# Two-layer transformer with attention, layer norm and a convolved gated feed-forward

A Trainium2 kernel in raw Bass, and a series of changes to it. Each change is traced through the code, then its result is given.

The kernel runs two layers of attention and gated feed-forward on one core, with a separate instruction stream for each engine and every cross-engine order made by semaphore counts. Weights arrive step by step in `w_raw`; ScalarE writes a rounded head into `w_hi`, Pool or VectorE writes the remainder into `w_lo`, and TensorE sums three products of heads and remainders in PSUM. In the up projection, NW = 20 steps each replace eight block products by seven, some of them taken on token mixtures T1 to T4 or on weight sums, and VectorE combines the seven results. ScalarE and VectorE then apply the convolution taps and SiLU, and Pool multiplies gate by value into `h_all`. `Half.at` adds a per-layer offset to each count, so one semaphore per name serves both layers.

## The inputs

The reference program's inputs, by name, type and shape:

~~~text
x: float32 [1, 512, 1024]
w_qkv_ab: float32 [1, 1024, 3072]
w_o_ab: float32 [1, 1024, 1024]
w_qkv_c: float32 [1, 1024, 3072]
w_o_c: float32 [1, 1024, 1024]
ln_mix_g: float32 [2, 1024]
ln_mix_b: float32 [2, 1024]
w_up: float32 [2, 1024, 5632]
conv_w: float32 [2, 3, 5632]
conv_b: float32 [2, 5632]
w_down: float32 [2, 2816, 1024]
ln_ffn_g: float32 [2, 1024]
ln_ffn_b: float32 [2, 1024]
~~~

## The kernel

This version passes the check below. Parts that the changes do not touch are left out, as marked.

~~~python
from contextlib import ExitStack
from itertools import chain
import concourse.bass as bass
from concourse import mybir
F32 = mybir.dt.float32
F32R = mybir.dt.float32r
ACT = mybir.ActivationFunctionType
ALU = mybir.AluOpType
P = 128
S, D, DEPTH = 512, 1024, 2
F = ((8 * D // 3 + 127) // 128) * 128
KD = D // P
KF = F // P
NT = S // P
HALF = D // 2
NPOS = 8
ALPHA = (2 * DEPTH) ** 0.25
EPS = 1e-5
SB_SCALE = 128 ** -0.5
MOBA_SCALE = 64 ** -0.5
FORBID = 1e30
UNIT = D
N_V, N_QK, N_O, N_UP, N_DN = KD // 2, NPOS, KD // 2, KF, KF // 2
AT_V = 1
AT_QK = N_V
AT_O = AT_QK + N_QK
AT_UP = AT_O + N_O
AT_DN = AT_UP + N_UP
PER_LAYER = AT_DN + N_DN
STEPS = DEPTH * PER_LAYER
AHEAD = (AT_UP, PER_LAYER, PER_LAYER + AT_UP)
def slot(c):
    return 2 if c in AHEAD else (c - sum(a < c for a in AHEAD)) % 2
EARLY = (24, 12)
FIRST = 2
NW = KF - FIRST
Q = 4 * P
TOK = S // 2
W11, SUM_Q, SUM_2, W22, SUM_1, W12, SUM_4 = range(7)
HEADS = (W11, SUM_Q, W22, SUM_2, SUM_1, W12, SUM_4)
T3, T2, T4, T1 = range(4)
def whole(c):
    return c - NW * ((c >= AT_DN) + (c >= PER_LAYER + AT_DN))
WARM = (20, 5)
def build(nc, x_in, w_stream, ident_in, rope_in, mask_in, tri_in, conv_in, ln_in, out):
    ctx = ExitStack()
    with ctx:
        def sb(name, shape, dt=F32, stack=ctx):
            return stack.enter_context(nc.sbuf_tensor(name, shape, dt))
        def sem(name):
            return ctx.enter_context(nc.semaphore(name))
        bank = [ctx.enter_context(nc.psum_tensor(f"bank{b}", [P, 512], F32)) for b in range(8)]
# ... lines 53 to 88 left out
            with ExitStack() as od:
                soft = [sb(f"soft{s}", [P, S], stack=od) for s in range(2)]
                tri = sb("tri", [P, P], stack=od)
        with ExitStack() as st:
            h_all = sb("h_all", [P, KF, S], stack=st)
            cg, cv, sig = ([sb(f"{n}0", [P, S], stack=st)] for n in ("cg", "cv", "sig"))
            sb("below_second", [P, S], stack=st)
            for n, tiles in (("cg", cg), ("cv", cv), ("sig", sig)):
                tiles.append(sb(f"{n}1", [P, S], stack=st))
            for_gates = sb("for_gates", [P, 2, TOK], stack=st)
            with_sixth, with_seventh = (sb(n, [P, TOK], stack=st) for n in ("with_sixth", "with_seventh"))
        with ExitStack() as st:
            sb("below_x_raw", [P, KF - 4, S], stack=st)
            x_raw = sb("x_raw", [P, 2, KD, P], stack=st)
        with ExitStack() as st:
            sb("below_ln", [P, KF, S], stack=st)
            ln_mul = sb("ln_mul", [P, D], stack=st)
            ln_junk = sb("ln_junk", [P, D], stack=st)
            with ExitStack() as last:
                ln_mul1 = sb("ln_mul1", [P, D], stack=last)
# ... lines 109 to 124 left out
        def product(i, t):
            if i == 2 * DEPTH - 1 and t % 2:
                return ln_mul1[:, :]
            return ln_mul[:, :]
        def tap(l, tile, k):
            return conv[:, bass.ds((tile + l * 2 * KF) * 4 + k, 1)]
        class Phase:
            def __init__(self, tag, names):
                self.by = {n: sem(f"{tag}_{n}") for n in names.split()}
            def __getitem__(self, n):
                return self.by[n]
        N_LAST = Phase("n", "scaled shifted")
        V = [Phase(f"v{l}", "rows act dve") for l in range(DEPTH)]
        both = "q_mm q_ok k_ok s_mm p_ok t_mm tev_a tev_v v_pos pv ot_hi ot_lo "
        A = [Phase("a0", both + "q_cp k_cp q_sw k_sw q_m k_m s_rd ex rc p_ok1"),
             Phase("a1", both + "zm ab e1 ln sp sc rr")]
        N = [Phase(f"n{i}", "rows sum mean sq lv y0 va nt mulg xn") for i in range(2 * DEPTH)]
        T = [Phase(f"t{i}", "mm hi lo") for i in range(2 * DEPTH)]
        class Half(Phase):
            each = {"x": 2, "tc": 2, "ts": 8, "th": 8, "tl_v": 4, "tl_p": 4, "a6": NW, "s": 2 * NW, "hi": 7 * NW,
                    "lo_p": 5 * NW, "lo_v": 2 * NW, "p": 6 * NW, "cp": NW, "cb": 5 * NW, "g_mm": FIRST, "cg": KF, "cv": KF, "g1": KF, "gc": KF,
                    "sg": KF, "v1": KF, "vc": KF, "h": KF}
            def __init__(self, by, l):
                self.by, self.l = by, l
            def at(self, n, count):
                return self.by[n], self.l * self.each[n] + count
        both_halves = {n: sem(f"w_{n}") for n in Half.each}
        U = W = [Half(both_halves, l) for l in range(DEPTH)]
        qs_full = [sem(f"qs_full{s}") for s in range(2)]
        qs_sum = [sem(f"qs_sum{s}") for s in range(2)]
        DN = [Phase(f"d{l}", "a_hi a_lo") for l in range(DEPTH)]
        block = ctx.enter_context(nc.Block())
        def turn_bank(j, dense):
            return 4 + j % 2 if dense else 4
        def filled(c, it):
            return 16 * (c // 2 + it + 1)
        def summed(l, c, it=0):
            return 16 * (l * NW // 2 + c // 2 + it + 1)
        def operand(l, e):
            return (slot(l * PER_LAYER + AT_UP + FIRST) + e // 4) % 2, slice(e % 4 * Q, (e % 4 + 1) * Q)
        @block.sync
        def _(sp):
            sp.dma_start(w_raw[0][:, 0:UNIT], w_stream[0, :, 0:UNIT]).then_inc(first_full, 16)
            for t in range(NT):
                sp.dma_start(x[:, t, :], x_in[t * P:(t + 1) * P, :]).then_inc(x_full[t], 16)
                if t == 1:
                    sp.dma_start(w_raw[0][:, UNIT:2 * UNIT], w_stream[0, :, UNIT:2 * UNIT])\
                        .then_inc(raw_full[0], 16)
            sp.dma_start(w_raw[1][:, :], w_stream[1]).then_inc(raw_full[1], 16)
            sp.dma_start(rope[:, :, :], rope_in).then_inc(even_full, 16)
            sp.dma_start(masks[:, :, :], mask_in).then_inc(even_full, 16)
            def load(c, it=0):
                sp.wait_ge(lo_ready, 2 * (c + 2 * it) - 2)
                sp.dma_start(w_raw[c % 2][:, :], w_stream[c + 2 * it]).then_inc(raw_full[c % 2], 16)
            def load_after(c):
                l, m = (c - 2) // PER_LAYER, (c - 2) % PER_LAYER - AT_UP - FIRST
                if 0 <= m < NW:
                    sp.wait_ge(*W[l].at("lo_p", 5 * m + 5))
                else:
                    sp.wait_ge(lo_ready, 2 * whole(c - 2) + 2)
                l, m = c // PER_LAYER, c % PER_LAYER - AT_UP - FIRST
                if 0 <= m < NW:
                    sp.dma_start(w_raw[c % 2][:, 0:3 * Q], w_stream[c, :, 0:3 * Q]).then_inc(raw_full[c % 2], 16)
                    if m == 0:
                        sp.wait_ge(N[2 * l]["xn"], NT)
# ... lines 190 to 193 left out
            def swap(dst, src, copied, swapped, i):
                sp.wait_ge(copied, i + 1)
                for n in range(2):
                    sp.dma_start(dst[n::2, :], src[1 - n::2, :]).then_inc(swapped, 16)
            def swaps(i):
                swap(qs, qc, A[0]["q_cp"], A[0]["q_sw"], i)
                swap(ks, kc, A[0]["k_cp"], A[0]["k_sw"], i)
# ... lines 201 to 225 left out
        def _(pool):
            def rest(c, it=0):
                s = c % 2
                for u in range(2):
                    pool.wait_ge(hi_ready, 2 * (whole(c) + 2 * it) + u + 1)
                    part = slice(u * UNIT, (u + 1) * UNIT)
                    pool.tensor_tensor(w_lo[slot(c)][:, part], w_raw[s][:, part],
                                       w_hi[slot(c)][:, part].bitcast(F32), ALU.subtract).then_inc(lo_ready, 1)
# ... lines 234 to 241 left out
            for l in range(DEPTH):
# ... lines 243 to 250 left out
                def position(j, it, dense):
                    pool.wait_ge(w_used, b + AT_QK + 2 * it + j + 1)
                    pool.tensor_copy(v_pos[j % 2][:, :, :], v_all[:, :, bass.ds((2 * it + j) * P, P)])\
                        .then_inc(A[l]["v_pos"], 1)
# ... lines 255 to 267 left out
                def token_sum(j):
                    pool.wait_ge(T[2 * l + 1]["lo"], 2 * j + 2)
                    pool.tensor_tensor(x_raw[:, j, :, :], xt_hi[:, :, j * P:(j + 1) * P].bitcast(F32),
                                       xt_lo[:, :, j * P:(j + 1) * P].bitcast(F32), ALU.add).then_inc(w["x"], 1)
                def t_rest(row, j, seen):
                    part = slice(j * P, (j + 1) * P)
                    pool.wait_ge(*w.at("th", seen))
                    pool.tensor_tensor(t_lo[:, row, :, part], t_raw[:, row, :, part],
                                       t_hi[:, row, :, part].bitcast(F32), ALU.subtract).then_inc(w["tl_p"], 1)
                def add_weights(m):
                    s = m % 2
                    pool.wait_ge(qs_full[s], 2 * summed(l, m))
                    pool.dma_start(qs_raw[s][:, :, :],
                                   w_stream[b + AT_UP + FIRST + m, :, 0:4 * Q]
                                   .rearrange("p (a b q) -> p a b q", a=2, b=2)[:, :, 0, :],
                                   accum_op=ALU.add).then_inc(qs_sum[s], 16)
                def w_rest(m, e, src):
                    s, part = operand(l, e)
                    pool.wait_ge(*w.at("hi", 7 * m + HEADS.index(e) + 1))
                    pool.tensor_tensor(w_lo[s][:, part], src, w_hi[s][:, part].bitcast(F32),
                                       ALU.subtract).then_inc(w["lo_p"], 1)
                def gate(f):
                    pool.wait_ge(*u.at("sg", f + 1))
                    pool.wait_ge(*u.at("vc", f + 1))
                    pool.tensor_tensor(h_all[:, f, :], sig[f % 2][:, :], cv[f % 2][:, :],
                                       ALU.mult).then_inc(u["h"], 1)
                token_sum(0)
                token_sum(1)
                add_weights(0)
                for j in range(2):
                    t_rest(T3, j, 4 * j + 1)
                    t_rest(T4, j, 4 * j + 4)
                for m in range(NW):
                    raw = w_raw[(b + AT_UP + FIRST + m) % 2]
                    w_rest(m, W11, raw[:, 0:Q])
                    w_rest(m, SUM_Q, qs_raw[m % 2][:, 0, :])
                    gate(m)
                    if m + 1 < NW:
                        add_weights(m + 1)
                    w_rest(m, W22, raw[:, 2 * Q:3 * Q])
                    w_rest(m, SUM_1, qs_raw[m % 2][:, 1, :])
                    w_rest(m, W12, raw[:, Q:2 * Q])
                gate(KF - 2)
                rest(b + AT_DN)
                gate(KF - 1)
                for c in range(b + AT_DN + 1, b + PER_LAYER):
                    rest(c)
            for t in range(2):
                pool.wait_ge(N_LAST["scaled"], t + 1)
                pool.tensor_tensor(x[:, t, :], x[:, t, :], shift[:, :], ALU.add).then_inc(N_LAST["shifted"], 1)
        @block.scalar
        def _(act):
            def heads(c, it=0, used=True):
                act.wait_ge(raw_full[c % 2], filled(c, it))
                if used:
                    act.wait_ge(w_used, c + 2 * it - 1)
                act.activation(w_hi[slot(c)][:, :], w_raw[c % 2][:, :], ACT.Copy).then_inc(hi_ready, 2)
            def load_gain(i):
                for row, dst in ((0, gain), (1, shift)):
                    act.dma_start(dst[:, :], ln_in[i, row:row + 1, :].broadcast_to([P, D])).then_inc(gb_full, 16)
            def xt_heads(i, t):
                act.wait_ge(T[i]["mm"], t + 1)
                for g in range(2):
                    act.activation(xt_hi[:, 4 * g:4 * g + 4, t * P:(t + 1) * P],
                                   bank[2 * t + g][:, :].rearrange("p (k q) -> p k q", k=4),
                                   ACT.Copy).then_inc(T[i]["hi"], 1)
            def norm_stats(i, t):
                n = N[i]
# ... lines 336 to 342 left out
                act.activation(stat[:, t, 5:6], stat[:, t, 4:5], ACT.Exp, scale=-0.5).then_inc(n["y0"], 1)
            def values(l):
                for t in range(NT):
                    if t < NT - 1:
                        act.wait_ge(V[l]["rows"], t + 1)
                    else:
                        act.wait_ge(w_used, l * PER_LAYER + AT_QK + 1)
                    act.activation(v_all[:, t, 0:HALF], bank[2 * t][:, :], ACT.Copy).then_inc(V[l]["act"], 1)
            def turn_out(a, j, g, dense):
                act.wait_ge(a["t_mm"], g + 1)
                act.activation(probs_t[0][:, 0:j + 1, j * P:(j + 1) * P],
                               bank[turn_bank(j, dense)][:, 0:(j + 1) * P].rearrange("p (k q) -> p k q", q=P),
                               ACT.Copy).then_inc(a["tev_a"], 1)
            def out_heads(a, i, slot):
                act.wait_ge(a["pv"], i + 1)
                act.activation(a_hi[:, bass.ds(i, 1), :],
                               bank[6 + slot][:, :].rearrange("p (a q) -> p a q", a=1),
                               ACT.Copy).then_inc(a["ot_hi"], 1)
            def even_body(b, c, it, dense, before):
                a = A[0]
                i = c + 2 * it
                def exps(qi):
                    L = (qi + 1) * P
# ... lines 366 to 370 left out
                def divide(qi):
                    e = probs[1][qi % 2][:, 0:(qi + 1) * P]
                    act.wait_ge(a["rc"], 8 * i + 2 * qi + 2)
                    act.activation(e, e, ACT.Copy, scale=sm[:, 1, qi % 2, 2:3]).then_inc(a["p_ok1"], 1)
                def turned(qi):
                    act.wait_ge(a["t_mm"], 4 * i + qi + 1)
                    act.activation(probs_t[1][:, 0:qi + 1, qi * P:(qi + 1) * P],
                                   bank[5][:, 0:(qi + 1) * P].rearrange("p (k q) -> p k q", q=P),
                                   ACT.Copy).then_inc(a["tev_a"], 1)
# ... lines 380 to 408 left out
                def weight_part(j):
                    g, L = 4 * i + j, (j + 1) * P
                    act.wait_ge(a["rr"], g + 1)
                    act.activation(probs[0][j % 2][:, 0:L], probs[0][j % 2][:, 0:L], ACT.Exp).then_inc(a["p_ok"], 1)
# ... lines 413 to 445 left out
            for l in range(DEPTH):
# ... lines 447 to 475 left out
                for i, after in ((2 * l, b + AT_O + 4), (2 * l + 1, b + PER_LAYER)):
                    if i % 2:
                        def chunk_heads(c, it=0, used=True):
                            j = c + 2 * it
                            act.wait_ge(*U[l].at("h", 2 * j + 2))
                            if used:
                                act.wait_ge(w_used, b + AT_DN + j - 1)
                            act.activation(a_hi[:, 2 * (c % 2):2 * (c % 2) + 2, :],
                                           h_all[:, bass.ds(2 * j, 2), :], ACT.Copy).then_inc(DN[l]["a_hi"], 1)
                        def gate_in(f, par):
                            act.activation(cg[par][:, :], bank[2 * par][:, :], ACT.Identity,
                                           bias=tap(l, f, 3), scale=tap(l, f, 2)).then_inc(u["cg"], 1)
                        def value_in(f, par):
                            act.activation(cv[par][:, :], bank[2 * par + 1][:, :], ACT.Identity,
                                           bias=tap(l, f + KF, 3),
                                           scale=tap(l, f + KF, 2)).then_inc(u["cv"], 1)
                        def silu(f, par):
                            act.wait_ge(*u.at("gc", f + 1))
                            act.activation(sig[par][:, :], cg[par][:, :], ACT.Silu).then_inc(u["sg"], 1)
                        def t_head(row, j, src, seen):
                            act.wait_ge(*w.at("ts", seen))
                            act.activation(t_hi[:, row, :, j * P:(j + 1) * P], src, ACT.Copy).then_inc(w["th"], 1)
                        def w_head(e, src):
                            s, part = operand(l, e)
                            act.activation(w_hi[s][:, part], src, ACT.Copy).then_inc(w["hi"], 1)
                        def freed(m, e):
                            if e == SUM_4:
                                act.wait_ge(w_used, b + AT_UP + FIRST + m)
                            else:
                                act.wait_ge(*w.at("p", 6 * (m - 1) + e + 1))
                        def keep_first(n, again=True):
                            act.wait_ge(*w.at("p", 6 * n + 1))
                            if again:
                                act.wait_ge(*w.at("cb", 5 * n))
                            act.activation(for_gates[:, 0, :], bank[4][:, 0:TOK], ACT.Copy).then_inc(w["cp"], 1)
                        def value_combined(n, par):
                            act.wait_ge(*w.at("cb", 5 * n + 4))
                            act.wait_ge(*u.at("h", n + FIRST - 1))
                            value_in(n + FIRST, par)
                        def gate_combined(n, par):
                            act.wait_ge(*w.at("cb", 5 * n + 5))
                            gate_in(n + FIRST, par)
                        def up_body(c, it, first=False, again=True):
                            m, par = c + 2 * it, c % 2
                            raw, q_s = w_raw[(b + AT_UP + FIRST + c) % 2], qs_raw[par]
                            if not first:
                                keep_first(m - 1, again)
                                freed(m, W11)
                            act.wait_ge(raw_full[(b + AT_UP + FIRST + c) % 2], filled(b + AT_UP + FIRST + c, it))
                            w_head(W11, raw[:, 0:Q])
                            if first:
                                act.wait_ge(*w.at("tl_v", 4))
                            else:
                                act.wait_ge(*w.at("lo_v", 2 * m - 1))
                            act.activation(bank[6][:, :], raw[:, 0:Q], ACT.Copy).then_inc(w["a6"], 1)
                            act.wait_ge(qs_sum[par], summed(l, c, it))
                            if not first:
                                freed(m, SUM_Q)
                            w_head(SUM_Q, q_s[:, 0, :])
                            silu(m, par)
                            if not first:
                                freed(m, W22)
                            w_head(W22, raw[:, 2 * Q:3 * Q])
                            act.wait_ge(*w.at("s", 2 * m + 2))
                            w_head(SUM_2, bank[6][:, :])
                            if first:
                                act.wait_ge(*u.at("g_mm", 2))
                                gate_in(1, 1)
                                act.wait_ge(w_used, b + AT_UP + 2)
                            else:
                                freed(m, SUM_1)
                            w_head(SUM_1, q_s[:, 1, :])
                            if first:
                                value_in(1, 1)
                            else:
                                value_combined(m - 1, 1 - par)
                                freed(m, W12)
                            w_head(W12, raw[:, Q:2 * Q])
                            if not first:
                                freed(m, SUM_4)
                            w_head(SUM_4, bank[7][:, :])
                            if not first:
                                gate_combined(m - 1, 1 - par)
                        act.preload_act_table(ACT.Silu)
                        act.wait_ge(conv_full, 16)
                        for j in range(2):
                            act.wait_ge(T[i]["lo"], 2 * j + 5)
                            act.activation(t_raw[:, T3, :, j * P:(j + 1) * P],
                                           bank[4 + 2 * j][:, :].rearrange("p (k q) -> p k q", k=4),
                                           ACT.Copy).then_inc(w["tc"], 1)
                        for j in range(2):
                            part = slice(j * P, (j + 1) * P)
                            high = bank[5 + 2 * j][:, :].rearrange("p (k q) -> p k q", k=4)
# ... lines 569 to 571 left out
                            t_head(T4, j, t_raw[:, T4, :, part], 4 * j + 4)
                        act.wait_ge(*u.at("g_mm", 1))
                        gate_in(0, 0)
                        act.wait_ge(w_used, b + AT_UP + 1)
                        value_in(0, 0)
                        up_body(0, 0, True)
# ... lines 578 to 582 left out
                        keep_first(last)
                        silu(KF - 2, 0)
                        down_first = b + AT_DN
                        act.wait_ge(raw_full[down_first % 2], filled(down_first, 0))
                        for g in range(2):
                            act.wait_ge(*w.at("p", 6 * last + 2 * g + 2))
                            part = slice(g * UNIT, (g + 1) * UNIT)
                            act.activation(w_hi[slot(down_first)][:, part], w_raw[down_first % 2][:, part],
                                           ACT.Copy).then_inc(hi_ready, 1)
                        chunk_heads(0, used=False)
                        value_combined(last, 1)
                        act.wait_ge(*w.at("lo_p", 5 * NW))
                        load_gain(i)
                        gate_combined(last, 1)
                        silu(KF - 1, 1)
                        act.wait_ge(w_used, down_first)
                        heads(down_first + 1, used=False)
                        act.preload_act_table_set("natural_log_exp_and_others")
                        chunk_heads(1, used=False)
                        chunk_heads(2)
                        heads(b + AT_DN + 2)
                        with act.Fori(0, 4) as it:
                            for j in (1, 2):
                                heads(b + AT_DN + 2 + j, it)
                                chunk_heads(j + 2, it)
                        if l < DEPTH - 1:
                            heads(after, used=False)
                    if i == 2 * DEPTH - 1:
                        def scaled(t):
                            act.wait_ge(N[i]["nt"], 2 * t + 2)
                            act.wait_ge(N[i]["mulg"], t + 1)
                            act.activation(x[:, t, :], product(i, t), ACT.Copy,
                                           scale=stat[:, t, 8:9]).then_inc(N_LAST["scaled"], 1)
# ... lines 616 to 621 left out
                    else:
# ... lines 623 to 626 left out
                        norm_stats(i, 2)
                        act.wait_ge(w_used, after - 1)
                        heads(after + 1, used=False)
                        norm_stats(i, 3)
                        xt_heads(i + 1, 2)
                        xt_heads(i + 1, 3)
                        if i % 2:
                            act.wait_ge(N[i]["xn"], NT)
                            load_gain(i + 1)
        @block.vector
        def _(dve):
            def xt_rests(i, t):
                for g in range(2):
                    dve.wait_ge(T[i]["hi"], 2 * t + g + 1)
                    part = xt_hi[:, 4 * g:4 * g + 4, t * P:(t + 1) * P]
                    dve.tensor_tensor(xt_lo[:, 4 * g:4 * g + 4, t * P:(t + 1) * P],
                                      bank[2 * t + g][:, :].rearrange("p (k q) -> p k q", k=4),
                                      part.bitcast(F32), ALU.subtract).then_inc(T[i]["lo"], 1)
            def norm_sum(i, t, halves=(0, 1)):
                n = N[i]
# ... lines 647 to 725 left out
            def rope_k_cos(a, s, i):
                dve.wait_ge(a["k_cp"], i + 1)
                dve.tensor_tensor(ka[s][:, :], kc[:, :], rope[:, 0, :], ALU.mult).then_inc(a["k_m"], 1)
            def rope_k_sin(a, s, i):
                dve.wait_ge(a["k_sw"], 32 * (i + 1))
                dve.tensor_tensor(ks[:, :], ks[:, :], rope[:, 1, :], ALU.mult).then_inc(a["k_m"], 1)
                dve.wait_ge(a["k_m"], 2 * i + 2)
                dve.tensor_tensor(ka[s][:, :], ka[s][:, :], ks[:, :], ALU.add).then_inc(a["k_ok"], 1)
            def turn_out(a, j, h, b, g):
                dve.wait_ge(a["t_mm"], g + 1)
                dve.tensor_copy(probs_t[h][:, 0:j + 1, j * P:(j + 1) * P],
                                bank[b][:, 0:(j + 1) * P].rearrange("p (k q) -> p k q", q=P))\
                    .then_inc(a["tev_v"], 1)
            def out_rests(a, i, par):
                dve.wait_ge(a["ot_hi"], i + 1)
                dve.tensor_tensor(a_lo[:, bass.ds(i, 1), :],
                                  bank[6 + par][:, :].rearrange("p (a q) -> p a q", a=1),
                                  a_hi[:, bass.ds(i, 1), :].bitcast(F32), ALU.subtract).then_inc(a["ot_lo"], 1)
            def even_body(c, it, dense, before, kind):
                a, i = A[0], c + 2 * it
                def bounds(qi):
                    L = (qi + 1) * P
# ... lines 748 to 774 left out
                def mask_diagonal(j):
                    dve.wait_ge(a["s_mm"], 4 * i + j + 1)
                    z = bank[2 + j % 2][:, j * P:(j + 1) * P]
                    dve.tensor_tensor(z, z, tri[:, :], ALU.add).then_inc(a["zm"], 1)
# ... lines 779 to 812 left out
            for l in range(DEPTH):
# ... lines 814 to 822 left out
                for t in range(NT):
                    if t < NT - 1:
                        dve.wait_ge(V[l]["rows"], t + 1)
                    else:
                        dve.wait_ge(w_used, l * PER_LAYER + AT_QK + 1)
                    dve.tensor_copy(v_all[:, t, HALF:D], bank[2 * t + 1][:, :]).then_inc(V[l]["dve"], 1)
                body(0, 0, True, False, 1)
# ... lines 830 to 836 left out
                def convolve(ps, acc, f, tile, begin, mid, end):
                    dve.wait_ge(*u.at(begin, f + 1))
                    dve.scalar_tensor_tensor(out=acc[:, 1:S], in0=ps[:, 0:S - 1],
                                             scalar=tap(l, tile, 1), in1=acc[:, 1:S],
                                             op0=ALU.mult, op1=ALU.add).then_inc(u[mid], 1)
                    dve.wait_ge(*u.at(mid, f + 1))
                    dve.scalar_tensor_tensor(out=acc[:, 2:S], in0=ps[:, 0:S - 2],
                                             scalar=tap(l, tile, 0), in1=acc[:, 2:S],
                                             op0=ALU.mult, op1=ALU.add).then_inc(u[end], 1)
                def gate_taps(f, par):
                    convolve(bank[2 * par], cg[par], f, f, "cg", "g1", "gc")
                def value_taps(f, par):
                    convolve(bank[2 * par + 1], cv[par], f, f + KF, "cv", "v1", "vc")
                def tokens_mixed(j):
                    part = slice(j * P, (j + 1) * P)
                    low, high = (bank[4 + 2 * j + g][:, :].rearrange("p (k q) -> p k q", k=4) for g in range(2))
                    dve.wait_ge(*w.at("tc", j + 1))
                    dve.tensor_tensor(t_raw[:, T3, :, part], t_raw[:, T3, :, part], high,
                                      ALU.subtract).then_inc(w["ts"], 1)
                    dve.wait_ge(*w.at("x", j + 1))
                    dve.tensor_tensor(t_raw[:, T1, :, part], low, x_raw[:, j, 0:4, :],
                                      ALU.subtract).then_inc(w["ts"], 1)
                    dve.wait_ge(*w.at("ts", 4 * j + 2))
                    dve.tensor_tensor(high, t_raw[:, T1, :, part], high, ALU.subtract).then_inc(w["ts"], 1)
                    dve.wait_ge(*w.at("ts", 4 * j + 3))
                    dve.tensor_tensor(t_raw[:, T4, :, part], x_raw[:, j, 4:8, :], high, ALU.add).then_inc(w["ts"], 1)
                def t_rest(row, j, src, seen):
                    part = slice(j * P, (j + 1) * P)
                    dve.wait_ge(*w.at("th", seen))
                    dve.tensor_tensor(t_lo[:, row, :, part], src[:, :, :], t_hi[:, row, :, part].bitcast(F32), ALU.subtract).then_inc(w["tl_v"], 1)
                def w_rest(m, e, src):
                    s, part = operand(l, e)
                    dve.wait_ge(*w.at("hi", 7 * m + HEADS.index(e) + 1))
                    dve.tensor_tensor(w_lo[s][:, part], src[:, :], w_hi[s][:, part].bitcast(F32),
                                      ALU.subtract).then_inc(w["lo_v"], 1)
                def combine(out, a0, a1, op):
                    dve.tensor_tensor(out, a0, a1, op).then_inc(w["cb"], 1)
                left, right = slice(0, TOK), slice(TOK, S)
                def gates_combined(n, par):
                    dve.wait_ge(w_used, b + AT_UP + FIRST + n + 1)
                    dve.wait_ge(*w.at("cb", 5 * n + 3))
                    both = bank[2 * par][:, :].rearrange("p (a q) -> p a q", a=2)
                    combine(both, both, for_gates[:, :, :], ALU.add)
                def early_products(n):
                    dve.wait_ge(*w.at("p", 6 * n + 3))
                    dve.wait_ge(*w.at("cp", n + 1))
                    combine(with_sixth[:, :], bank[5][:, right], for_gates[:, 0, :], ALU.add)
                    dve.wait_ge(*w.at("cb", 5 * n + 1))
                    combine(with_seventh[:, :], bank[5][:, left], with_sixth[:, :], ALU.subtract)
                def values_combined(n, par):
                    values = bank[2 * par + 1]
                    dve.wait_ge(*w.at("p", 6 * n + 5))
                    combine(for_gates[:, 1, :], with_sixth[:, :], values[:, right], ALU.subtract)
                    dve.wait_ge(*w.at("cb", 5 * n + 3))
                    both = values[:, :].rearrange("p (a q) -> p a q", a=2)
                    combine(both, both, with_seventh[:, None, :].broadcast_to([P, 2, TOK]), ALU.add)
                def second_sum(m, c):
                    dve.wait_ge(*w.at("a6", m + 1))
                    dve.tensor_tensor(bank[6][:, :], bank[6][:, :], qs_raw[c % 2][:, 1, :], ALU.add).then_inc(w["s"], 1)
                def fourth_sum(m, c):
                    dve.wait_ge(*w.at("s", 2 * m + 1))
                    dve.tensor_tensor(bank[7][:, :], bank[6][:, :], w_raw[(b + AT_UP + FIRST + c) % 2][:, Q:2 * Q],
                                      ALU.add).then_inc(w["s"], 1)
                def up_body(c, it, level=2):
                    m, par = c + 2 * it, c % 2
                    n, other = m - 1, 1 - par
                    if level > 1:
                        gates_combined(m - 2, par)
                    if level > 0:
                        value_taps(m, par)
                        gate_taps(m, par)
                        w_rest(n, SUM_4, bank[7])
                    dve.wait_ge(qs_sum[par], summed(l, c, it))
                    second_sum(m, c)
                    if level > 0:
                        early_products(n)
                    dve.wait_ge(raw_full[(b + AT_UP + FIRST + c) % 2], filled(b + AT_UP + FIRST + c, it))
                    fourth_sum(m, c)
                    if level > 0:
                        values_combined(n, other)
                    w_rest(m, SUM_2, bank[6])
                def chunk_rests(c, it=0):
                    j = c + 2 * it
                    dve.wait_ge(DN[l]["a_hi"], j + 1)
                    k = 2 * (c % 2)
                    dve.tensor_tensor(a_lo[:, k:k + 2, :], h_all[:, bass.ds(2 * j, 2), :],
                                      a_hi[:, k:k + 2, :].bitcast(F32), ALU.subtract).then_inc(DN[l]["a_lo"], 1)
                dve.wait_ge(conv_full, 16)
                tokens_mixed(0)
# ... lines 926 to 952 left out
        def _(pe):
# ... lines 954 to 992 left out
            def row_steps(*args, **kw):
                for _ in row_tiles(*args, **kw):
                    pass
# ... lines 996 to 1025 left out
            def project_early(a, l, b, c, it):
                pe.wait_ge(a["q_ok" if l else "q_cp"], c + 2 * it)
                yield from col_unit(b + AT_QK + c, it, 0, bank[0], a["q_mm"], part=slice(0, EARLY[l]))
            def project(a, l, b, c, it):
                yield from col_unit(b + AT_QK + c, it, 0, bank[0], a["q_mm"], part=slice(EARLY[l], None))
                yield from col_unit(b + AT_QK + c, it, 1, bank[1], None)
# ... lines 1032 to 1038 left out
                def fill(n):
                    for _ in range(share[n] if n < len(share) else 0):
                        next(more, None)
# ... lines 1042 to 1098 left out
                def fill(n):
                    for _ in range(n):
                        next(more, None)
                def scores(j, p=par):
                    pe.matmul(bank[2 + j % 2][:, 0:(j + 1) * P], qa[p][:, j * P:(j + 1) * P],
                              ka[p][:, 0:(j + 1) * P], start=True, stop=True).then_inc(a["s_mm"], 1)
# ... lines 1105 to 1148 left out
            def keep_warm(n):
                for _ in range(n):
                    pe.matmul(bank[7][:, 0:P], v_all[:, 0, 0:P], v_all[:, 0, 0:P], start=True, stop=True)
# ... lines 1152 to 1157 left out
            for l in range(DEPTH):
                b = l * PER_LAYER
                def turning(i):
                    def before(t, n, g):
                        if t == NT - 1:
                            turn_x(i, n)
                    return before
# ... lines 1165 to 1176 left out
                def v_meanwhile(_):
                    for _ in range(12):
                        next(v_first)
# ... lines 1180 to 1190 left out
                def bank_free(t, n, g):
                    a = A[l]
                    if (t, g) == (0, 0) and l == 0:
                        pe.wait_ge(a["q_cp"], NPOS)
                    if t == 3:
                        pe.wait_ge(a["ot_lo"], NPOS - 1 + g)
                def outputs(visits, partial):
                    return row_tiles(out_steps[:2], (a_hi, a_lo), True, False, None, visits, bank_free, partial)
# ... lines 1199 to 1219 left out
                def x_part(k, tokens):
                    return xt_hi[:, k, tokens], xt_lo[:, k, tokens]
                def t_part(row):
                    return t_hi[:, row, :, :], t_lo[:, row, :, :]
                def product(e, tokens, out):
                    s, part = operand(l, e)
                    for k in range(4):
                        at = slice(part.start + k * P, part.start + (k + 1) * P)
                        for v, (lhs, rhs) in enumerate(((w_hi, tokens[0]), (w_hi, tokens[1]), (w_lo, tokens[0]))):
                            mm = pe.matmul(out, lhs[s][:, at], rhs[:, k, :], start=(k, v) == (0, 0),
                                           stop=(k, v) == (3, 2))
                    mm.then_inc(w_used if e == SUM_4 else w["p"], 1)
                def up_body(c, it, first=False, again=True):
                    n, par = c + 2 * it, c % 2
                    gates, values = bank[2 * par], bank[2 * par + 1]
                    pe.wait_ge(*w.at("lo_p", 5 * n + 1))
                    if first:
                        pe.wait_ge(*w.at("tl_v", 4))
                    if again:
                        pe.wait_ge(*w.at("cp", n))
                    product(W11, x_part(low, left), bank[4][:, left])
                    pe.wait_ge(*w.at("lo_p", 5 * n + 2))
                    if first:
                        pe.wait_ge(*w.at("tl_p", 4))
                    if again:
                        pe.wait_ge(*w.at("cb", 5 * n - 3))
                    product(SUM_Q, t_part(T3), bank[5][:, left])
                    pe.wait_ge(*w.at("lo_v", 2 * n + 1))
                    product(SUM_2, t_part(T2), bank[5][:, right])
                    pe.wait_ge(*w.at("lo_p", 5 * n + 3))
                    pe.wait_ge(*u.at("vc", n + 1))
                    product(W22, t_part(T4), values[:, left])
                    pe.wait_ge(*w.at("lo_p", 5 * n + 4))
                    product(SUM_1, t_part(T1), values[:, right])
                    pe.wait_ge(*w.at("lo_p", 5 * n + 5))
                    pe.wait_ge(*u.at("gc", n + 1))
                    product(W12, x_part(high, left), gates[:, left])
                    pe.wait_ge(*w.at("lo_v", 2 * n + 2))
                    product(SUM_4, x_part(high, right), gates[:, right])
                def up_half(half, unit):
                    for _ in col_unit(b + AT_UP + 1, 0, unit, bank[2 + unit], U[l]["g_mm"], half):
                        pass
# ... lines 1262 to 1269 left out
                def down(pairs, first, last):
                    steps = [(b + AT_DN + c, it, 2 * (c % 2)) for c, it in pairs]
                    turn = turning(2 * l + 2) if last and l < DEPTH - 1 else None
                    def chunk(t, n, g):
                        if turn:
                            turn(t, n, g)
                        if first and t == 0:
                            pe.wait_ge(*u.at("vc", KF - 1))
                            pe.wait_ge(*u.at("gc", KF - 1))
                        if first and t == 2:
                            pe.wait_ge(*w.at("cb", 5 * NW - 3))
                        if first and t == 1:
                            pe.wait_ge(*u.at("vc", KF))
                            pe.wait_ge(*u.at("gc", KF))
                        if t == 0:
                            c, it = pairs[n]
                            pe.wait_ge(DN[l]["a_lo"], c + 2 * it + 1)
                    row_steps(steps, (a_hi, a_lo), first, last, N[2 * l + 1]["rows"],
                              (last_two if l < DEPTH - 1 else last_four) if last else
                              one_step[:1] + one_step[2:] + one_step[1:2] if first else one_step, chunk)
# ... lines 1290 to 1294 left out
def launch_arrays(x, w_qkv_ab, w_o_ab, w_qkv_c, w_o_c, ln_mix_g, ln_mix_b,
                  w_up, conv_w, conv_b, w_down, ln_ffn_g, ln_ffn_b):
    import numpy as np
    def columns(w, tiles):
        w = w.reshape(KD, P, -1, P)
        return np.stack([w[:, :, t, :].transpose(1, 0, 2).reshape(P, D) for t in tiles])
    def steps(units):
        return np.ascontiguousarray(units.reshape(-1, 2, P, UNIT).transpose(0, 2, 1, 3)).reshape(-1, P, 2 * UNIT)
# ... lines 1303 to 1323 left out
    rope = np.stack([np.tile(np.repeat(cos, 2, axis=0), (2, 1)), np.tile(sin, (2, 1))], axis=1)
# ... lines 1325 to 1335 left out
def kernel(**inputs):
# ... lines 1337 to 1341 left out
    args = [nc.dram_tensor(name, a.shape, F32, kind="ExternalInput").ap() for name, a in arrays.items()]
    out = nc.dram_tensor("out", (S, D), F32, kind="ExternalOutput").ap()
# ... lines 1344 to 1347 left out
~~~

## The check

Each version is built for the chip and then run in the instruction-level simulator with its race detector on. The run must end, and the outputs must be finite and agree with the reference within bounds. A version can fail by a data race (a PSUM bank conflict among them), a semaphore race, a deadlock, NaN or inf, wrong values, a read of memory that it has not written, or a refusal by the build. The simulator fills memory that was never written with NaN and refuses most reads of bytes that still belong to an earlier tile.

## Change 1, to the kernel above

~~~diff
--- before.py
+++ after.py
@@ -556,7 +556,6 @@
                             w_head(SUM_4, bank[7][:, :])
                             if not first:
                                 gate_combined(m - 1, 1 - par)
-                        act.preload_act_table(ACT.Silu)
                         act.wait_ge(conv_full, 16)
                         for j in range(2):
                             act.wait_ge(T[i]["lo"], 2 * j + 5)
@@ -589,16 +588,15 @@
                             part = slice(g * UNIT, (g + 1) * UNIT)
                             act.activation(w_hi[slot(down_first)][:, part], w_raw[down_first % 2][:, part],
                                            ACT.Copy).then_inc(hi_ready, 1)
-                        chunk_heads(0, used=False)
+                            chunk_heads(g, used=False)
                         value_combined(last, 1)
+                        act.wait_ge(w_used, down_first)
+                        heads(down_first + 1, used=False)
+                        gate_combined(last, 1)
                         act.wait_ge(*w.at("lo_p", 5 * NW))
                         load_gain(i)
-                        gate_combined(last, 1)
                         silu(KF - 1, 1)
-                        act.wait_ge(w_used, down_first)
-                        heads(down_first + 1, used=False)
                         act.preload_act_table_set("natural_log_exp_and_others")
-                        chunk_heads(1, used=False)
                         chunk_heads(2)
                         heads(b + AT_DN + 2)
                         with act.Fori(0, 4) as it:
~~~

The change drops the Silu table preload and, at the end of the up phase, moves chunk_heads(1), heads(down_first + 1) and gate_combined(last, 1) earlier. Two things are to be checked: whether the Silu table is active at every silu call without the preload, and whether chunk_heads(1) and heads(down_first + 1), now ahead of the lo_p wait, touch only bytes that are ready and free.

The removed line is `act.preload_act_table(ACT.Silu)`; `silu` still issues `ACT.Silu`. The Trainium skill (ScalarE: Activation LUTs) states that a compiler pass puts a load before every activation that needs one, so the table is active there. `act.preload_act_table_set("natural_log_exp_and_others")` stays behind `silu(KF - 1, 1)`.

`chunk_heads(1)` waits for h >= 4, so the rows of `h_all` it reads are written. It fills `a_hi[:, 2:4, :]`, whose attention contents served step b + 13; ScalarE had passed `act.wait_ge(w_used, b + AT_UP + 1)`, count b + 17, before the up steps.

`heads(down_first + 1)` keeps `act.wait_ge(w_used, down_first)` ahead of it. Count b + 38 comes from the SUM_4 product of n = 19, before which TensorE awaited lo_p 5 * 19 + 5 = 100 and lo_v 40. TensorE, Pool and VectorE have thus finished with that `w_hi` slot. `gates_combined(19)` awaits b + 38 too, so `gate_combined` gains only the wait for step b + 39's load, which awaits that same lo_p 100.

Verdict: it passes the check.

Result: the version passed the check.

## Change 2, to the kernel above

~~~diff
--- before.py
+++ after.py
@@ -291,19 +291,19 @@
                     pool.wait_ge(*u.at("vc", f + 1))
                     pool.tensor_tensor(h_all[:, f, :], sig[f % 2][:, :], cv[f % 2][:, :],
                                        ALU.mult).then_inc(u["h"], 1)
+                pool.wait_ge(N[2 * l]["xn"], NT)
                 token_sum(0)
                 token_sum(1)
-                add_weights(0)
+                w_rest(0, W11, w_raw[(b + AT_UP + FIRST) % 2][:, 0:Q])
                 for j in range(2):
                     t_rest(T3, j, 4 * j + 1)
                     t_rest(T4, j, 4 * j + 4)
                 for m in range(NW):
                     raw = w_raw[(b + AT_UP + FIRST + m) % 2]
-                    w_rest(m, W11, raw[:, 0:Q])
+                    if m:
+                        w_rest(m, W11, raw[:, 0:Q])
                     w_rest(m, SUM_Q, qs_raw[m % 2][:, 0, :])
                     gate(m)
-                    if m + 1 < NW:
-                        add_weights(m + 1)
                     w_rest(m, W22, raw[:, 2 * Q:3 * Q])
                     w_rest(m, SUM_1, qs_raw[m % 2][:, 1, :])
                     w_rest(m, W12, raw[:, Q:2 * Q])
~~~

The change removes both add_weights calls from the Pool stream, adds a wait on xn before token_sum, and moves the first w_rest for W11 ahead of the t_rest calls. Two things are to be checked: whether w_rest(0, W11) can get its hi count without needing a later Pool instruction, and whether qs_raw still receives its sums and qs_sum the counts that the scalar and vector engines await.

`w_rest(0, W11)` awaits hi >= 7 * 0 + 0 + 1 = 1. ScalarE gives that count at `w_head(W11, raw[:, 0:Q])`, whose own wait is on `raw_full`. The `t_rest` calls now behind it raise tl_p, which TensorE awaits only after its W11 product, and T4's mixture needs `token_sum`, which stays ahead. Pool passes, and lo_p becomes 1.

In the version it starts from, `add_weights(m)` raises `qs_sum[m % 2]` by 16, and `summed(l, m)` asks for exactly one such 16 per call: `summed(0, 0)` is 16 for `add_weights(0)`. With both calls gone, `qs_sum[0]` stays at 0. ScalarE's first `up_body` stops at `act.wait_ge(qs_sum[par], summed(l, c, it))`, before `w_head(SUM_Q, ...)`, leaving hi at 1. VectorE stops at the same count ahead of `second_sum(0, 0)`.

Pool's `w_rest(0, SUM_Q)` needs hi 2, so lo_p stays at 1. TensorE's SUM_Q product needs lo_p 2, and the sync queue's `load_after(b + 20)` needs lo_p 5. Nothing further on Pool's stream raises `qs_sum`, so all five streams stay parked.

Verdict: it deadlocks.

Result: the version deadlocked.

~~~text
DeadlockException: Deadlock detected!
simulate(): machine quiescent with 16 timeline(s) still parked — deadlock:
  core 0 I-152: parked on SemWait { wait: SyncWait { sync_type: semaphore, id: 228, ant_name: Some("w_lo_p"), wait_mode: sem_ge_imm, wait_value: Some(5), wait_reg: None }, receive_overhead_ns: 0 }
  core 0 I-1690: parked on SemWait { wait: SyncWait { sync_type: semaphore, id: 244, ant_name: Some("qs_sum0"), wait_mode: sem_ge_imm, wait_value: Some(16), wait_reg: None }, receive_overhead_ns: 8 }
  core 0 I-1692: parked on DeviceAcquire { device: Engine { engine: Activation, component: WAIT_STAGE }, role: OTHER, parts: DeviceParts { mask: 65535, mode: 0 } }
  core 0 I-1693: parked on DeviceAcquire { device: Engine { engine: Activation, component: WAIT_STAGE }, role: OTHER, parts: DeviceParts { mask: 65535, mode: 0 } }
[cut]
~~~

## Change 3, to the kernel above

~~~diff
--- before.py
+++ after.py
@@ -887,7 +887,7 @@
                     values = bank[2 * par + 1]
                     dve.wait_ge(*w.at("p", 6 * n + 5))
                     combine(for_gates[:, 1, :], with_sixth[:, :], values[:, right], ALU.subtract)
-                    dve.wait_ge(*w.at("cb", 5 * n + 3))
+                    dve.wait_ge(*w.at("cb", 5 * n + 2))
                     both = values[:, :].rearrange("p (a q) -> p a q", a=2)
                     combine(both, both, with_seventh[:, None, :].broadcast_to([P, 2, TOK]), ALU.add)
                 def second_sum(m, c):
~~~

The change lowers the cb count awaited before the second combine in values_combined from 5 * n + 3 to 5 * n + 2. Two things are to be checked: whether a count of 5 * n + 2 means that with_seventh is fully written, and whether the in-place write to values[:, right] is ordered behind the preceding combine's read of it without a wait on that combine.

Each step makes five cb increments on VectorE. In `up_body` the order is `gates_combined(m - 2)`, then `early_products(n)`, then `values_combined(n)` with n = m - 1. Counts 5n + 1 and 5n + 2 are thus the two combines of `early_products`, the second of which writes `with_seventh`. A count of 5n + 2 does mean that this operand is complete.

Count 5n + 3 belongs to `combine(for_gates[:, 1, :], with_sixth[:, :], values[:, right], ALU.subtract)`, which reads columns 256 to 511 of the values bank. The very next VectorE instruction is `combine(both, both, ...)`, which overwrites all 512 columns. For n = 0 its wait is now cb >= 2, already met by `early_products(0)` whether or not the third combine has finished. No semaphore count covers that read, so the write to bank 1 is unordered against it.

VectorE's queue is strict FIFO, but that alone does not show that the read has finished. The check accepts no such order between these two consecutive instructions, and reports a race.

Verdict: it fails with a data race.

Result: the version failed with a data race.

~~~text
RaceCondition: Single-core race (core 0)
WRITE(bank1) without proper synchronization with prior op READ(bank1) which is DVE instruction #436, but this WRITE is only synchronized with DVE instructions through #434.
Prior Instruction I-3975 : DVE TensorTensor wait:S[w_p]>=5 out=[dt.float32@for_gates_set+256:[[512, 128], [1, 256]]] in=[dt.float32@with_sixth_set:[[256, 128], [1, 256]], dt.float32@bank1_set+256:[[512, 128], [1, 256]]] op=AluOpType.subtract  update:S[w_cb]++1
Current Instruction I-3977 : DVE TensorTensor wait:S[w_cb]>=2 out=[dt.float32@bank1_set:[[512, 128], [1, 512]]] in=[dt.float32@bank1_set:[[512, 128], [1, 512]], dt.float32@with_seventh_set:[[256, 128], [0, 2], [1, 256]]] op=AluOpType.add  update:S[w_cb]++1
~~~

## Change 4, to the kernel above

~~~diff
--- before.py
+++ after.py
@@ -95,8 +95,8 @@
             sb("below_second", [P, S], stack=st)
             for n, tiles in (("cg", cg), ("cv", cv), ("sig", sig)):
                 tiles.append(sb(f"{n}1", [P, S], stack=st))
-            for_gates = sb("for_gates", [P, 2, TOK], stack=st)
-            with_sixth, with_seventh = (sb(n, [P, TOK], stack=st) for n in ("with_sixth", "with_seventh"))
+            first_product, with_sixth, with_seventh, with_fifth = (sb(n, [P, TOK], stack=st)
+                                                                   for n in ("p1c", "uc", "dc", "wc"))
         with ExitStack() as st:
             sb("below_x_raw", [P, KF - 4, S], stack=st)
             x_raw = sb("x_raw", [P, 2, KD, P], stack=st)
@@ -142,7 +142,7 @@
         T = [Phase(f"t{i}", "mm hi lo") for i in range(2 * DEPTH)]
         class Half(Phase):
             each = {"x": 2, "tc": 2, "ts": 8, "th": 8, "tl_v": 4, "tl_p": 4, "a6": NW, "s": 2 * NW, "hi": 7 * NW,
-                    "lo_p": 5 * NW, "lo_v": 2 * NW, "p": 6 * NW, "cp": NW, "cb": 5 * NW, "g_mm": FIRST, "cg": KF, "cv": KF, "g1": KF, "gc": KF,
+                    "lo_p": 5 * NW, "lo_v": 2 * NW, "p": 6 * NW, "cp": NW, "cb": 7 * NW, "g_mm": FIRST, "cg": KF, "cv": KF, "g1": KF, "gc": KF,
                     "sg": KF, "v1": KF, "vc": KF, "h": KF}
             def __init__(self, by, l):
                 self.by, self.l = by, l
@@ -506,14 +506,14 @@
                         def keep_first(n, again=True):
                             act.wait_ge(*w.at("p", 6 * n + 1))
                             if again:
-                                act.wait_ge(*w.at("cb", 5 * n))
-                            act.activation(for_gates[:, 0, :], bank[4][:, 0:TOK], ACT.Copy).then_inc(w["cp"], 1)
+                                act.wait_ge(*w.at("cb", 7 * n - 1))
+                            act.activation(first_product[:, :], bank[4][:, 0:TOK], ACT.Copy).then_inc(w["cp"], 1)
                         def value_combined(n, par):
-                            act.wait_ge(*w.at("cb", 5 * n + 4))
+                            act.wait_ge(*w.at("cb", 7 * n + 5))
                             act.wait_ge(*u.at("h", n + FIRST - 1))
                             value_in(n + FIRST, par)
                         def gate_combined(n, par):
-                            act.wait_ge(*w.at("cb", 5 * n + 5))
+                            act.wait_ge(*w.at("cb", 7 * n + 7))
                             gate_in(n + FIRST, par)
                         def up_body(c, it, first=False, again=True):
                             m, par = c + 2 * it, c % 2
@@ -854,10 +854,11 @@
                     dve.tensor_tensor(t_raw[:, T3, :, part], t_raw[:, T3, :, part], high,
                                       ALU.subtract).then_inc(w["ts"], 1)
                     dve.wait_ge(*w.at("x", j + 1))
-                    dve.tensor_tensor(t_raw[:, T1, :, part], low, x_raw[:, j, 0:4, :],
+                    dve.tensor_tensor(t_raw[:, T1, :, part], x_raw[:, j, 0:4, :], low,
                                       ALU.subtract).then_inc(w["ts"], 1)
                     dve.wait_ge(*w.at("ts", 4 * j + 2))
-                    dve.tensor_tensor(high, t_raw[:, T1, :, part], high, ALU.subtract).then_inc(w["ts"], 1)
+                    dve.scalar_tensor_tensor(out=high, in0=t_raw[:, T1, :, part], scalar=-1.0, in1=high, op0=ALU.mult,
+                                             op1=ALU.subtract).then_inc(w["ts"], 1)
                     dve.wait_ge(*w.at("ts", 4 * j + 3))
                     dve.tensor_tensor(t_raw[:, T4, :, part], x_raw[:, j, 4:8, :], high, ALU.add).then_inc(w["ts"], 1)
                 def t_rest(row, j, src, seen):
@@ -873,23 +874,24 @@
                     dve.tensor_tensor(out, a0, a1, op).then_inc(w["cb"], 1)
                 left, right = slice(0, TOK), slice(TOK, S)
                 def gates_combined(n, par):
+                    gates = bank[2 * par]
                     dve.wait_ge(w_used, b + AT_UP + FIRST + n + 1)
-                    dve.wait_ge(*w.at("cb", 5 * n + 3))
-                    both = bank[2 * par][:, :].rearrange("p (a q) -> p a q", a=2)
-                    combine(both, both, for_gates[:, :, :], ALU.add)
+                    combine(gates[:, left], gates[:, left], first_product[:, :], ALU.add)
+                    dve.wait_ge(*w.at("cb", 7 * n + 3))
+                    combine(gates[:, right], gates[:, right], with_fifth[:, :], ALU.add)
                 def early_products(n):
                     dve.wait_ge(*w.at("p", 6 * n + 3))
                     dve.wait_ge(*w.at("cp", n + 1))
-                    combine(with_sixth[:, :], bank[5][:, right], for_gates[:, 0, :], ALU.add)
-                    dve.wait_ge(*w.at("cb", 5 * n + 1))
+                    combine(with_sixth[:, :], bank[5][:, right], first_product[:, :], ALU.add)
+                    dve.wait_ge(*w.at("cb", 7 * n + 1))
                     combine(with_seventh[:, :], bank[5][:, left], with_sixth[:, :], ALU.subtract)
                 def values_combined(n, par):
                     values = bank[2 * par + 1]
                     dve.wait_ge(*w.at("p", 6 * n + 5))
-                    combine(for_gates[:, 1, :], with_sixth[:, :], values[:, right], ALU.subtract)
-                    dve.wait_ge(*w.at("cb", 5 * n + 3))
-                    both = values[:, :].rearrange("p (a q) -> p a q", a=2)
-                    combine(both, both, with_seventh[:, None, :].broadcast_to([P, 2, TOK]), ALU.add)
+                    combine(with_fifth[:, :], values[:, right], with_sixth[:, :], ALU.add)
+                    dve.wait_ge(*w.at("cb", 7 * n + 2))
+                    combine(values[:, left], values[:, left], with_seventh[:, :], ALU.add)
+                    combine(values[:, right], with_seventh[:, :], values[:, right], ALU.subtract)
                 def second_sum(m, c):
                     dve.wait_ge(*w.at("a6", m + 1))
                     dve.tensor_tensor(bank[6][:, :], bank[6][:, :], qs_raw[c % 2][:, 1, :], ALU.add).then_inc(w["s"], 1)
@@ -1242,7 +1244,7 @@
                     if first:
                         pe.wait_ge(*w.at("tl_p", 4))
                     if again:
-                        pe.wait_ge(*w.at("cb", 5 * n - 3))
+                        pe.wait_ge(*w.at("cb", 7 * n - 5))
                     product(SUM_Q, t_part(T3), bank[5][:, left])
                     pe.wait_ge(*w.at("lo_v", 2 * n + 1))
                     product(SUM_2, t_part(T2), bank[5][:, right])
@@ -1277,7 +1279,7 @@
                             pe.wait_ge(*u.at("vc", KF - 1))
                             pe.wait_ge(*u.at("gc", KF - 1))
                         if first and t == 2:
-                            pe.wait_ge(*w.at("cb", 5 * NW - 3))
+                            pe.wait_ge(*w.at("cb", 7 * NW - 5))
                         if first and t == 1:
                             pe.wait_ge(*u.at("vc", KF))
                             pe.wait_ge(*u.at("gc", KF))
~~~

The change splits for_gates into separate tiles, reverses the sign of T1, and replaces the two wide combines by narrower ones, making seven cb increments per step. Two things are to be checked: whether every use of T1 and its product absorbs the reversed sign, and whether the renumbered cb waits order each combine, including the overwrite of values[:, right], after the writes and reads it depends on.

T1 changes from `low` minus `x_raw[:, j, 0:4, :]` to its negative. Its reader in `tokens_mixed` multiplies by -1.0 before subtracting `high`, so T2 and T4 keep their values. `product(SUM_1, t_part(T1), values[:, right])` now leaves the negated product: `with_fifth` adds it to `with_sixth` where it was subtracted, and the last combine takes `with_seventh` minus it where it was added. Both signs cancel.

Per step, `early_products` makes cb 1 and 2, `values_combined` 3 to 5, `gates_combined` 6 and 7. TensorE's 7 * n - 5 is count 2 of step n - 1, the last read of bank 5. `keep_first`'s 7 * n - 1 is that step's count 6, the last read of `first_product`. `value_in` and `gate_in` follow counts 5 and 7, and `with_fifth` is awaited at 3.

Combines 4 and 5 await count 2, which completes `with_seventh`. Combine 3 reads `values[:, right]` and combine 5 overwrites it, with combine 4 between them. The Trainium skill (VectorE: DVE Perf Modes) states that one intervening DVE op removes a stale same-engine read after a write on trn2; it does not speak of a write after a read, and no awaited count covers combine 3 here, so that this overwrite is accepted is only likely.

Verdict: it passes the check.

Result: the version passed the check.
